# A change to a kernel

A Trainium2 kernel in raw Bass. Each change is traced through the code before it is run; then its result is given, and at the end why.

## The inputs

From the reference program:

~~~python
D_MODEL = 1024
BATCH = 1
SEQ = 512
DEPTH = 1
HEAD_DIM = 64
GRID_W = 64
NA_HEADS = 8
NA_WIN_ROWS = 8
NA_WIN_COLS = 16
NA_QCOL_BLOCK = 16
NA_KCOL_BLOCK = NA_QCOL_BLOCK + NA_WIN_COLS
DIL_CONFIGS = ((128, 1), (512, 4), (2048, 16))
DIL_HEADS_PER_GROUP = 4
DIL_N_GROUPS = len(DIL_CONFIGS)
DIL_QBLOCK = 64
ROT_DIM = HEAD_DIM // 4
ROPE_THETA = 500000.0
NA_WIDTH = NA_HEADS * HEAD_DIM
DIL_WIDTH = DIL_N_GROUPS * DIL_HEADS_PER_GROUP * HEAD_DIM
DIL_OUT_WIDTH = DIL_HEADS_PER_GROUP * HEAD_DIM
IN_WIDTH = 3 * NA_WIDTH + 3 * DIL_WIDTH + 2 * D_MODEL
PEER_HEADS = 8
PEER_NKEYS = 128
PEER_NEXPERTS = PEER_NKEYS * PEER_NKEYS
PEER_QDIM = 256
PEER_TOPK = 16
PEER_CHUNK = 256
PLE_DIM = 256
RMS_EPS = 1e-6
DEPTH_2 = 2
CHUNK = 64
N_EVEN = (DEPTH_2 + 1) // 2
N_ODD = DEPTH_2 // 2
DIFF_HEADS = 4
DIFF_HEAD_DIM = 64
DIFF_V_DIM = 2 * DIFF_HEAD_DIM
DIFF_WIDTH = DIFF_HEADS * DIFF_V_DIM
Q_BLOCK = 128
POOL_WINDOWS = (2, 4, 8, 16)
POOL_GROUPS = len(POOL_WINDOWS)
def setup_inputs(seed=0):
    out = dict(first_inputs(seed))
    for name, value in second_inputs(seed + 1).items():
        if name != "x":
            out[name + "_2"] = value
    return out
def setup_inputs(seed=0):
    import zlib
    import numpy as np
    out = dict(_drawn_inputs(seed))
    spreads = {}
    factors = {'qk_norm_dil': 2.931,
     'norm_ple': 3.419,
     'norm_final_2': 8.08,
     'ab_lambda_2': 3.387,
     'ab_subln_2': 5.201,
     'gla_b_gk_2': 3.288,
     'gla_norm_2': 27.522,
     'norm_ffn_2': 3.887}
    for name, (base, spread) in spreads.items():
        noise = np.random.default_rng([zlib.crc32(name.encode()), seed]).standard_normal(out[name].shape)
        drawn = base * np.exp(spread * noise) if base else spread * noise
        out[name] = jnp.asarray(drawn.astype(out[name].dtype))
    for name, factor in factors.items():
        out[name] = (out[name] * factor).astype(out[name].dtype)
    return out
~~~

## The kernel

This version passes the check below. Parts that the changes do not touch are left out, as marked.

~~~python
from contextlib import ExitStack
import concourse.bass as bass
from concourse import mybir
import numpy as np
F32 = mybir.dt.float32
F32R = mybir.dt.float32r
U32 = mybir.dt.uint32
I32 = mybir.dt.int32
ACT = mybir.ActivationFunctionType
ALU = mybir.AluOpType
AX = mybir.AxisListType
P = 128
T = 512
D = 1024
DC = D // P
TT = T // P
# ... lines 17 to 22 left out
NA_BLOCKS = GW // NB_COLS
NA_START = [min(max(j * NB_COLS - 8, 0), GW - NB_WIN) for j in range(NA_BLOCKS)]
NA_SLOT = [0, 1, 1, 0]
NA_OFF = [0, -8, -16]
RPB_PAD = 64
NA0, DIFF0 = 16, 32
DIL_SLOT = [0, 1, 1, 2]
DIL_START = [0, 64, 192, 256]
PH, NK, TOPK = 8, 128, 16
GB = 64
TD = T - P
VR = 12
NA = 16
LAST = NK - DC
ZW, ZN, ZQ = 256, 8, 24
SP0, SP1 = 8, 118
LAM_INIT = 0.8 - 0.6 * 1.0
CH = P
NCH = T // CH
LEVELS = (64, 32, 16, 8, 4, 2, 1)
NL = len(LEVELS)
GH = 4
T_QKD = 0
T_QKNA = 12
T_VD12 = 20
T_VA = 24
T_VD0 = 28
T_GATE = 30
T_OUT = 54
T_QUERY = 62
T_U = 78
T_V = T_U + 128
T_PLE = T_V + 128
T_AB = T_PLE + 10
T_ABO = T_AB + 16
T_F0 = T_ABO + 8
T_GLA = T_F0 + 64
T_GLO = T_GLA + 24
# ... lines 61 to 67 stand in the diff
W_AB = W_PLE + 10
W_F0 = W_AB + 24
W_GLA = W_F0 + 32
W_F1 = W_GLA + 32
H_MIX = 8
H_UP = 24
H_CAT = 48
H_LO = 72
H_NORM = [0, 16, 32, 40, 56, 64, 80, 88]
def raw(n):
    return n - DC * sum(h < n for h in (H_NORM[0], H_NORM[1], H_NORM[2], H_NORM[3], H_CAT, H_NORM[4], H_NORM[5], H_NORM[6]))
X_MIX = 8
X_PEER = X_MIX + DC
X_PLE = X_PEER + DC
X_AB = X_PLE + DC
X_F0 = X_AB + 4 * DC
X_GLA = X_F0 + DC
X_F1 = X_GLA + 4 * DC
QK_BANK = [5, 0, 1, 6, 7]
V_BANK = [5, 4, 0, 1] * 4 + [5, 4, 6, 7]
MS_BANK = [4, 5, 7, 7, 3, 3, 7, 3]
POOL_BANK = [7, 0, 1, 6]
AB_ORDER = [0, 1, 4, 5, 8, 9, 2, 12, 6, 13, 3, 14, 7, 15, 10, 11]
def diff_at(s):
    i, h = divmod(s % 8, 2)
    return i, h + s // 8 * 2
HALVES = [slice(0, 256), slice(256, T)]
C_GAIN = 0
C_QK = 64
C_SUBLN = 68
C_POOL = 69
C_BGK = 73
C_GLAN = 77
C_EPS = 85
C_LAM = 96
C_END = 352
WARM = 24
M_ID, M_D, M_256, M_128, M_64, M_ROT = range(6)
# ... lines 106 to 108 left out
def rounded(n):
    return n + 1 - sum(w <= n for w in WHOLE)
# ... lines 111 to 178 left out
def program(nc, a, out, gates):
    with ExitStack() as ctx:
        sems = {}
        def S(name):
            if name not in sems:
                sems[name] = ctx.enter_context(nc.semaphore(name))
            return sems[name]
# ... lines 186 to 215 left out
        def first_stat(s, e):
            if s < 8:
                u, c = divmod(s, 2)
                return sb12[:, 0, 2 * c + e, u:u + 1], sb12[:, 1, 2 * c + e, u:u + 1]
            if s < NA0:
                j, c = divmod(s - 8, 2)
# ... lines 222 to 227 left out
        class Area:
            def __init__(self, at=0):
                self.at = at
            def take(self, *dims, dt=F32):
                size = int(np.prod(dims))
                if dt is F32R:
                    v = over(arena_at, self.at, [P, *dims], dt)
                    self.at += size
                    return v[tuple(slice(None) for _ in range(len(dims) + 1))]
                v = arena[:, self.at:self.at + size]
                self.at += size
                assert self.at <= ARENA, self.at
                if dt is not F32:
                    v = v.bitcast(dt)
                if len(dims) == 1:
                    return v
                names = "abcd"[:len(dims)]
                left = " ".join(names)
                return v.rearrange(f"p ({left}) -> p {left}", **dict(zip(names[1:], dims[1:])))
        A = Area()
# ... lines 248 to 256 left out
        naT = Area(at_na).take(4, T)
        at_rope = A.at
        rope = A.take(2, T)
        dilT = Area(at_rope).take(2, T)
        assert at_rope == at_na + 4 * T
        cat = Area(at_na).take(6, T)
        cat_high = Area(at_vd).take(6, T, dt=F32R)
        cat_low = Area(at_na).take(6, T, dt=F32R)
        at_bias = A.at
        nabias = A.take(2, 8, 256)
        hu = [Area(at).take(DC, T, dt=F32R) for at in (at_blk, at_bias)]
# ... lines 268 to 271 left out
        A.at = at_work
# ... lines 273 to 278 left out
        sq_high = Area(at_vd).take(2, T, dt=F32R)
        sq_low = over(sq_at, 0, [P, 2, T], F32R)
        m64 = Area(at_na).take(P, dt=F32R)
        assert A.at <= at_work + 6 * T
        A.at = at_work + 6 * T
# ... lines 284 to 290 left out
        mS = Area(0).take(2, DC, T, dt=F32R)
        B = Area(2 * DC * T)
# ... lines 293 to 299 left out
        rows = a["ev"].rearrange("n e c o -> (n e) (c o)")
        gflat = gates.rearrange("b n p t -> (b n p t)")[0:NK * NK * TD]
        gtab = gflat.rearrange("(n p t) -> n p t", p=NK, t=TD)
        gate1 = gflat.rearrange("(n one) -> n one", one=1)
        gzero = gflat.rearrange("(q p n c) -> q p n c", q=ZQ, p=P, c=ZW)
        actS = Area().take(2, 2, 8, T, dt=F32R)
        actE = Area().take(NA, 2, TD, dt=F32R)
        ga = Area(2 * 2 * 8 * T).take(2, T)
        pT = Area(2 * 2 * 8 * T + 2 * T).take(2, T)
        C2 = Area()
        qh = C2.take(2, 2, T)
        ssb = C2.take(PH, 8, P)
        sbk = C2.take(8, P)
        cand = C2.take(4, 256)
        cand2 = C2.take(4, 256)
        oneh = C2.take(2, 64, 16)
        C = Area(2 * P * GB)
        assert C2.at <= C.at
        keys = C.take(2, P)
        iota = C.take(P)
        top = C.take(8, 16)
        tix = C.take(8, 16, dt=U32)
        tixf = C.take(8, 16)
        pos = C.take(64, dt=U32)
        pab = C.take(2, 64, dt=U32)
        pabf = C.take(2, 64)
        choice = C.take(2, TT, 16)
        score = C.take(TT, PH, TOPK)
        gsum = C.take(TT)
        chosen = C.take(TT, P)
        g_at = C.take(TT - 1, P, dt=U32)
        g_atf = C.take(TT - 1, 16)
        gneg = C.take(2, TT, 16)
        tok = C.take(TT)
        s_row = C.take(P, dt=U32)
        s_el = C.take(P, dt=U32)
        s_act = C.take(P)
        at_ch = ARENA - 2 * DC * T
# ... lines 338 to 349 stand in the diff
        esig = E.take(2, T)
        et = E.take(2, T)
        F = Area()
        dq = F.take(4, T)
        dk = F.take(4, T)
        dv = F.take(4, T)
        du = F.take(4, T)
        dot = F.take(4, T)
        poolc = F.take(4, T)
        poolw = F.take(4, P)
        diffm = F.take(T)
        dsc = F.take(3, 2, T)
        dpt = F.take(2, T)
        st2 = F.take(2, 8)
        sumr = F.take(16, 2)
        ptmp = F.take(2, T)
        lam = F.take(8)
        st3 = F.take(16)
        lamp = F.take(2, HD)
        assert F.at <= ARENA - 2 * DC * T
        G = Area()
        lq = G.take(GH, T)
        lk = G.take(GH, T)
        lv = G.take(TT, D)
        at_sg = G.at
        lg = G.take(DC, T)
        lb = G.take(GH, T)
        latt = G.take(TT, GH, P)
        at_lev = G.at
        lqs = G.take(2, GH * T)
        lks = G.take(2, GH * T)
        lev = G.take(NL + 1, P, dt=I32)
        ebl = G.take(GH * NCH)
        at_gw = G.at
        gkw = G.take(8, 16)
        gkwh = G.take(8, 16, dt=F32R)
        gkwl = Area(at_gw).take(8, 16, dt=F32R)
# ... lines 387 to 389 left out
        lz = Area(at_lev).take(4, T)
        la = Area(at_lev + 4 * T).take(4, T)
        loT = Area(at_lev + 8 * T).take(DC, T)
        lsq = Area(at_lev + 6 * T).take(DC, CH)
        lkt = Area(at_gw).take(TT, GH, P)
# ... lines 395 to 398 left out
        def _(sp):
# ... lines 400 to 403 left out
            def tile(n, src):
                if n >= RING:
                    sp.wait_ge(S("tile_done"), n - RING + 1)
# ... lines 407 to 432 left out
            def pack_in(r):
                k, i = divmod(r, PACK)
# ... lines 435 to 439 left out
            def pack_out(r):
                k, i = divmod(r, PACK)
# ... lines 442 to 484 left out
            for e in range(2):
                for n in range(2):
                    for c in range(2):
                        q = 4 * n + 2 * c + e
                        sp.dma_start(g_row[e * HD:(e + 1) * HD, n, c, :],
                                     shares[q:q + 1, :].to_broadcast([HD, T])).then_inc(S("st_moved"), 16)
            sp.wait_ge(S("zeroed"), 1)
            for q in range(ZQ):
                tile(T_GATE + RING + q, a["w"][T_GATE + RING + q])
                sp.dma_start(gzero[q], zero[:, :].unsqueeze(1).to_broadcast([P, NK * NK * TD // (ZQ * P * ZW), ZW]))\
# ... lines 495 to 502 left out
            tiles(T_QUERY + 6, T_U, T_QUERY + 6)
            def act_in(k, n):
                sp.dma_start(va_in[:, k % 4, 0:TD], acts[bass.ds(n, 1), :, 0:TD].rearrange("n p t -> p (n t)"))\
                    .then_inc(S(f"a_in{k % 4}"), 16)
                sp.dma_start(gtile[:, k % 4, 0:TD], gtab[bass.ds(n, 1)].rearrange("n p t -> p (n t)"))\
                    .then_inc(S(f"a_in{k % 4}"), 16)
            def act_out(k):
                sp.wait_ge(S("e_read"), k + 1)
                sp.dma_start(acts[k], ua[:, k % 4, :]).then_inc(S(f"a_out{k % 4}"), 16)
            def down(layer, g, c):
                return a["w2"][layer, 8 * g:8 * g + 8, :, c, :].rearrange("k p o -> p k o")
            for k in range(NK):
                tile(T_U + k, a["eu"][k])
                if k >= 4:
                    act_out(k - 4)
            for t in range(TT - 1):
                sp.wait_ge(S(f"g_put{t}"), 16 * PH * TOPK)
# ... lines 520 to 522 left out
            def out_tile(g, r):
                n = T_V + r
                sp.wait_ge(S("tile_done"), g * 16 + (n - RING + 1))
# ... lines 526 to 587 left out
        def _(gp):
# ... lines 589 to 601 left out
            def keep(n):
                gp.wait_ge(S(f"w{n % RING}"), 16 * (n // RING + 1))
                gp.wait_ge(S("w_split"), n)
                gp.sem_inc(S("w_split"), 1)
            gp.memset(zero[:, :], 0.0).then_inc(S("zeroed"), 1)
            gp.wait_ge(S("half_high"), 1)
            gp.tensor_tensor(rlow[:, 0, 0:4, :], ring[:, 0, 0:4, :], rhigh[:, 0, 0:4, :].bitcast(F32),
                             ALU.subtract).then_inc(S("half_split"), 1)
            gp.wait_ge(S("w_high"), 1)
            gp.tensor_tensor(rlow[:, 0, 4:8, :], ring[:, 0, 4:8, :], rhigh[:, 0, 4:8, :].bitcast(F32),
                             ALU.subtract).then_inc(S("w_split"), 1)
            for n in range(1, RING - 1):
                split(n, n)
            def square_low(i):
                gp.wait_ge(S("qk_high"), i + 1)
                gp.tensor_tensor(sq_low[:, i % 2, :], sq[:, i % 2, :], sq_high[:, i % 2, :].bitcast(F32), ALU.subtract)\
                    .then_inc(S("qk_low"), 1)
            gp.wait_ge(S("eps_done"), 1)
            for i in range(20):
                v = sq[:, i % 2, :]
                gp.wait_ge(S("qk_sq"), i + 1)
                gp.tensor_tensor(v, v, eps_v, ALU.add).then_inc(S("qk_eps"), 1)
                if i >= 1:
                    square_low(i - 1)
                splits(RING - 1 + i, RING + i)
            square_low(19)
            splits(RING + 19, T_GATE)
            for o in range(DC):
                splits(T_GATE + 3 * o, T_GATE + 3 * o + 3)
            splits(T_OUT, T_QUERY)
            splits(T_QUERY, U_LOW)
            gp.wait_ge(S("table_zero"), 16 * ZQ)
            for h in range(PH):
                gp.wait_ge(S("gate_done"), h + 1)
                for t in range(TT - 1):
                    if h >= 1:
                        gp.wait_ge(S(f"g_put{t}"), 16 * TOPK * h)
# ... lines 639 to 645 stand in the diff
                    gp.wait_ge(S("sp_fma"), j - VR + 1)
                gp.indirect_dma_start(vrow[j % VR], None, rows,
                                      bass.IndirectOffsetOnAxis(ap=s_row[:, j:j + 1], axis=0))\
                    .then_inc(S(f"vrow{j // 2 % (VR // 2)}"), 16)
            def pick_act(j):
                if j % 16 == 0 and j >= 32:
                    gp.wait_ge(S("sp_mul"), j // 16 - 1)
                gp.indirect_dma_start(s_act[:, j:j + 1], None, acts1,
                                      bass.IndirectOffsetOnAxis(ap=s_el[:, j:j + 1], axis=0))\
                    .then_inc(S(f"s_act{j // 16 % 2}"), 16)
            gp.wait_ge(S("s_listed"), 4)
            for j in range(6):
                fetch_row(j)
            for e in range(4):
                gp.wait_ge(S(f"a_out{e}"), 16 * 32)
            for i in range(4):
                pick_act(i)
            gp.wait_ge(S("tile_done"), T_V)
            for i in range(6):
                fetch_row(6 + i)
                pick_act(4 + 2 * i)
                pick_act(5 + 2 * i)
            for r in range(RING, NK):
                picks = list(range(acts_picked(r - 1), acts_picked(r)))
                fetches = list(range(max(VR, rows_fetched(r - 1)), rows_fetched(r)))
                for i in range(max(len(picks), len(fetches))):
                    if i < len(picks):
                        pick_act(picks[i])
                    if i < len(fetches):
                        fetch_row(fetches[i])
            gp.wait_ge(S("w_split"), T_PLE)
            for half in range(2):
                keep(T_PLE + 5 * half)
                splits(T_PLE + 5 * half + 1, T_PLE + 5 * half + 5)
            splits(T_AB, T_AB + 10)
            gp.wait_ge(S("pool_in"), 48)
            n = 0
            for gi in range(4):
# ... lines 684 to 689 left out
                for lvl in range(gi + 1):
# ... lines 691 to 693 left out
                    gp.tensor_tensor(d2[:, w:T], src[:, w:T], src[:, 0:T - w], ALU.add).then_inc(S("pool_a"), 1)
# ... lines 695 to 717 left out
        def _(pe):
# ... lines 719 to 731 left out
            def linear(n, bank, h=hS, hwait=None, middle=None):
# ... lines 733 to 740 left out
                m.then_inc(S("tile_done"), 1)
# ... lines 742 to 750 left out
            def tokens_of(t):
                return slice(t * P, (t + 1) * P)
# ... lines 753 to 761 left out
            for c in range(DC):
# ... lines 763 to 770 left out
                if c == DC - 1:
                    m.then_inc(S("tile_done"), 1)
            def value(n):
                k, t = divmod(n, TT)
# ... lines 775 to 781 left out
                if t == TT - 1:
                    pe.wait_ge(S("v_done"), n + 1)
                    pe.sem_inc(S("tile_done"), 2)
# ... lines 785 to 791 left out
            for i in range(22):
# ... lines 793 to 805 left out
                k, r = divmod(i - 9, PACK)
# ... lines 807 to 836 left out
            def na_scores(s):
                j, c = divmod(s - NA0, 4)
# ... lines 839 to 844 left out
            def block_scores(s):
                j, c = divmod(s - 8, 2)
                for e in range(2):
                    q = slice(e * HD, (e + 1) * HD)
# ... lines 849 to 851 left out
            def class_scores(s):
                u, c = divmod(s, 2)
                for g in (1, 2):
                    for e in range(2):
                        q = slice(e * HD, (e + 1) * HD)
# ... lines 857 to 869 left out
            def first_out(s):
# ... lines 871 to 877 left out
                for half in range(2):
                    for e in range(2):
                        if s < 8:
                            u, c = divmod(s, 2)
                            h = 2 * c + e
                            v = vd12[:, u, half * 256 + h * HD:half * 256 + (h + 1) * HD]
                        elif s < NA0:
                            j, c = divmod(s - 8, 2)
# ... lines 886 to 889 left out
                        else:
                            j, c = divmod(s - NA0, 4)
# ... lines 892 to 922 left out
            for o in range(DC):
# ... lines 924 to 935 left out
                m.then_inc(S("tile_done"), 1)
# ... lines 937 to 941 left out
            for i in range(PH + 1):
                if i < PH:
# ... lines 944 to 964 left out
            def up(n, e, g=0, step=0, h=hS):
# ... lines 966 to 971 left out
                m.then_inc(S("tile_done"), 1)
            def down(n, e, x, half, g=0, step=0):
# ... lines 974 to 981 left out
                m.then_inc(S("tile_done"), 1)
            pe.wait_ge(S("s_copied"), 7)
            pe.wait_ge(S("h_done"), H_UP + 8)
            for k in range(NK):
                up(T_U + k, k)
            def expert(k, g=0, step=0):
# ... lines 988 to 990 left out
                for c in (4, 5, 6, 7, 0, 1, 2, 3):
                    if k == 0 and c == 0 and not step:
                        pe.wait_ge(S("e_read"), NK)
                    m = three(pb[:, c, 0:TD], rhigh[:, n % RING, c, :], rlow[:, n % RING, c, :],
                              actE[:, k % NA, 0, :], actE[:, k % NA, 1, :], k == 0 and not step, False)
                m.then_inc(S("tile_done"), 1)
            def rows_turned(c):
                for y in s_sum:
                    mm(pb[:, c, TD:T], y[:, c * P:(c + 1) * P], mat(M_ID), start=False, stop=False)
            def last_experts(c):
# ... lines 1001 to 1003 left out
                for k in range(DC):
                    m = three(pb[:, c, 0:TD], rhigh[:, n % RING, k, :], rlow[:, n % RING, k, :],
                              actE[:, (LAST + k) % NA, 0, :], actE[:, (LAST + k) % NA, 1, :], False, k == DC - 1)
                m.then_inc(S("tile_done"), 1)
            pe.wait_ge(S("s_copied"), PH)
# ... lines 1009 to 1022 left out
            for half in range(2):
# ... lines 1024 to 1029 left out
                m.then_inc(S("tile_done"), 1)
# ... lines 1031 to 1042 left out
            def diff_value(n, bank, chunks=range(DC)):
# ... lines 1044 to 1048 left out
                if n % TT == TT - 1:
                    pe.wait_ge(S("dv_done"), n + 1)
                    pe.sem_inc(S("tile_done"), 2)
# ... lines 1052 to 1066 left out
            def beside(i):
# ... lines 1068 to 1073 left out
                elif i < 9:
# ... lines 1075 to 1081 left out
                    if i == 8:
                        m.then_inc(S("tile_done"), 1)
# ... lines 1084 to 1086 left out
                else:
                    n, half = divmod(i, 2)
# ... lines 1089 to 1142 left out
            for o in range(DC):
                if o < 4:
                    abo_half(o, range(4)).then_inc(S("tile_done"), 1)
# ... lines 1146 to 1148 left out
            def last_down(n, x):
# ... lines 1150 to 1168 left out
                part(1, range(4, 8)).then_inc(S("tile_done"), 1)
# ... lines 1170 to 1197 left out
            for n in range(4 * TT):
# ... lines 1199 to 1208 left out
                if n % TT == TT - 1:
                    pe.wait_ge(S("lv_done"), n + 1)
                    pe.sem_inc(S("tile_done"), 2)
# ... lines 1212 to 1218 left out
            for n in range(NL + 1):
# ... lines 1220 to 1228 left out
                for t in range(TT):
                    for h in range(GH):
                        at = slice(h * T + t * P, h * T + (t + 1) * P)
# ... lines 1232 to 1268 left out
            def glo_half(o, half):
                w = slot(T_GLO + o)
                at = slice(half * 2 * CH, (half + 1) * 2 * CH)
# ... lines 1272 to 1278 left out
                if half == 1:
                    m.then_inc(S("tile_done"), 1)
# ... lines 1281 to 1309 left out
        def _(sc):
# ... lines 1311 to 1357 left out
            for i in range(22):
                if i < 20:
                    sc.wait_ge(S("tile_done"), T_QKD + i + 1)
# ... lines 1361 to 1378 left out
                if 2 <= i < 18:
                    e, c = divmod(i - 2, DC)
# ... lines 1381 to 1444 left out
            def gate_exp(h):
                sc.wait_ge(S("gate_neg"), h + 1)
                sc.activation(gneg[:, h % 2, :, :], gneg[:, h % 2, :, :], ACT.Exp).then_inc(S("gate_exp"), 1)
            for i in range(PH + 1):
                if i < PH:
                    for half in range(2):
                        parts(T_QUERY + 2 * i + half + 3)
                        sc.wait_ge(S("tile_done"), T_QUERY + 2 * i + half + 1)
                        if i >= 2:
                            sc.wait_ge(S("s_done"), i - 1)
                        sc.activation(qh[:, i % 2, half, :], pb[:, (0, 6)[i % 2] + half, :], ACT.Copy)\
                            .then_inc(S("q_copied"), 1)
                        if i == 1:
                            for c in range(4 * half, 4 * half + 4):
                                high(H_UP + c, hS[:, 0, c, :], sq[:, c % 2, :])
                if i == 1:
                    sc.wait_ge(S("r_turned"), 48)
                if i >= 1:
                    s = i - 1
                    sc.wait_ge(S("s_done"), s + 1)
                    b0 = 2 + 2 * (s % 2)
                    for t in range(TT):
                        m = sc.activation(ssb[:, s, t:2 * TT:TT, :], pb[:, b0:b0 + 2, t * P:(t + 1) * P], ACT.Identity,
                                          scale=r_col[:, t:t + 1])
                    m.then_inc(S("s_copied"), 1)
                if i == 6:
                    gate_exp(0)
            def gelu(k):
                parts(T_U + k + 3)
                sc.wait_ge(S("tile_done"), T_U + k + 1)
                if k >= 4:
                    sc.wait_ge(S(f"a_out{k % 4}"), 16 * (k // 4))
                sc.activation(ua[:, k % 4, :], pb[:, k % 4, :], ACT.Gelu).then_inc(S("e_read"), 1)
            def act_high(e, half, k, g=0, step=0):
                sc.wait_ge(S("e_raw"), g * step + (e + 1))
                sc.activation(actS[:, half, 0, k, :], std[:, k % 2, :], ACT.Copy).then_inc(S("e_high"), 1)
            def gated_high(k, g=0, step=0):
                sc.wait_ge(S("e_raw"), g * step + (k + 1))
                if k >= NA:
                    sc.wait_ge(S("tile_done"), g * step + (T_V + k - NA + 1))
# ... lines 1485 to 1493 stand in the diff
            for r in range(8):
                parts(T_V + r + 3)
                gated_high(8 + r)
            with sc.Fori(0, 6) as g:
                for r in range(8, 24):
                    m = T_V + r + 3
                    part(m % RING, g * 64 + 16 * (m // RING + 1))
                    gated_high(8 + r, g, 16)
            made[0] = T_V + 107
            for r in range(104, NK):
                parts(T_V + r + 3)
                if r < 120:
                    gated_high(8 + r)
                if r >= 120:
                    plain(2, r - 120, X_PEER, hS)
            def norm_plain(k, x0, t0):
                for c in range(DC):
                    parts(t0 - 5 + c)
                    plain(k, c, x0, hF)
                mean_root(k)
            def hidden(t0, e0, k_next, x_next):
                for i, (kind, j) in enumerate(ffn_tiles()):
                    parts(min(t0 + i + 3, T_END - 1))
                    if kind == "v":
                        if j >= 24:
                            if k_next == 5:
                                plain(5, j - 24, x_next, hS)
                            elif j < 31:
                                square(k_next, j - 24, x_next)
                        continue
                    e, k = e0 + j, j % 8
                    sc.wait_ge(S("e_read"), e + 1)
                    sc.wait_ge(S("e_act"), e - 1)
                    sc.activation(std[:, j % 2, :], ga[:, j % 2, :], ACT.Square).then_inc(S("e_raw"), 1)
                    if k >= 1:
                        act_high(e - 1, j // 8 % 2, k - 1)
                    if k == 7:
# ... lines 1531 to 1553 left out
            def between(i):
                if i in (2, 4, 6, 9):
                    j = min(i // 2 - 1, 3)
                    sc.wait_ge(S("tile_done"), T_AB + 8 + 2 * j)
# ... lines 1558 to 1660 left out
            for n in range(NL + 1):
                if n + 1 < NL:
                    level_exp(n + 1)
                sc.wait_ge(S("tile_done"), T_GLA + 16 + n + 1)
# ... lines 1665 to 1679 left out
            def high_piece(i):
                c, n0, n1 = pieces[i]
                at = slice(c * CH, (c + 1) * CH)
# ... lines 1683 to 1708 left out
        def _(ve):
# ... lines 1710 to 1717 left out
            def sum_square(k, c):
# ... lines 1719 to 1721 left out
                ve.tensor_tensor(sq_sum, sq_sum, sq[:, c % 2, :], ALU.add).then_inc(S("sq_added"), 1)
# ... lines 1723 to 1737 left out
            ve.tensor_scalar(eps_v, pb[:, MS_BANK[0], :], EPS, EPS, ALU.add, ALU.mult).then_inc(S("eps_done"), 1)
            ve.reciprocal(r0, r0).then_inc(S("rstd_done"), 1)
            ve.wait_ge(S("tables_in"), 32)
            def turn_pack(k):
# ... lines 1742 to 1748 left out
                ve.tensor_tensor(x, x, y, ALU.add).then_inc(S("rope_step"), 1)
            for i in range(20):
# ... lines 1751 to 1772 left out
                k, r = divmod(i - 7, PACK)
# ... lines 1774 to 1790 left out
            def smax_of(parts):
                for dst, src, mask, low in parts:
                    m = ve.tensor_tensor_reduce(dst, src, mask, -1.0, 3e38, ALU.add, ALU.min, low)
                m.then_inc(S("at_max"), 1)
            def first_mask(s, e):
# ... lines 1796 to 1799 left out
                j, c = divmod(s - NA0, 4)
# ... lines 1801 to 1818 left out
            def first_outp(s):
                z = pb[:, 6 + s % 2, 0:P]
                if s < 8:
                    u, c = divmod(s, 2)
                    return ve.tensor_copy(dilT[:, c, u:T:4], z)
                if s < NA0:
                    j, c = divmod(s - 8, 2)
# ... lines 1826 to 1828 left out
                j, c = divmod(s - NA0, 4)
# ... lines 1830 to 1835 left out
            def dil_shares(i):
# ... lines 1837 to 1843 left out
                if i == NA0 + 9:
# ... lines 1845 to 1849 left out
                    ve.tensor_tensor(z12, low[:, 1, :], high[:, 1, :], ALU.add).then_inc(S("dil_stat"), 1)
# ... lines 1851 to 1860 left out
                if i == 34:
                    ve.wait_ge(S("dil_stat"), 10)
                    ve.tensor_tensor(dilT, dilT, o0, ALU.add).then_inc(S("dil_stat"), 1)
# ... lines 1864 to 1882 left out
            def merge(o, to):
                b0 = (o % 2) * 4
                if o == 0:
                    ve.wait_ge(S("rstd_done"), 1)
                for e in range(2):
                    ve.wait_ge(S("tile_done"), T_GATE + 3 * o + e + 1)
                    ve.tensor_tensor(sig[:, o % 2, e, :], pb[:, b0 + e, :], r0, ALU.mult).then_inc(S("g_scaled"), 1)
                ve.wait_ge(S("tile_done"), T_GATE + 3 * o + 3)
                ve.wait_ge(S("sig_done"), 2 * o + 2)
                ve.tensor_tensor(mt[:, o % 2, :, :], pb[:, b0 + 2:b0 + 4, :], sig[:, o % 2, :, :], ALU.mult)\
                    .then_inc(S("own_step"), 1)
                ve.wait_ge(S("own_step"), 36 + o + 1)
                return ve.tensor_tensor(to, mt[:, o % 2, 0, :], mt[:, o % 2, 1, :], ALU.add)
            split(H_MIX, merge, sq, lambda c: c, mS)
            def add_x(c, bank):
                return ve.tensor_tensor(xT[:, c, :], pb[:, bank, :], xT[:, c, :], ALU.add)\
                    .then_inc(S("x_upd"), 1)
            for o in range(DC):
                if o >= 2:
                    sum_square(1, o - 1)
                ve.wait_ge(S("tile_done"), T_OUT + o + 1)
                add_x(o, o % 4)
                if o >= 1:
                    low_plain(1, o - 1, hF)
            low_plain(1, 7, hF)
            sum_square(1, 7)
            invert_root(1)
            split(H_UP,
                  lambda c, to: ve.scalar_tensor_tensor(to, xT[:, c, :], col(C_GAIN + 8 + c), r_row,
                                                        ALU.mult, ALU.mult),
                  sq, lambda c: c, hS)
            def weight_low(n):
                ve.wait_ge(S("w_high"), rounded(n))
                ve.tensor_tensor(rlow[:, n % RING, :, :], ring[:, n % RING, :, :], rhigh[:, n % RING, :, :].bitcast(F32),
                                 ALU.subtract).then_inc(S("w_split"), 1)
            lowered = [U_LOW]
            def low_next():
# ... lines 1920 to 1941 stand in the diff
                                            ALU.add, tok[:, t:t + 1])
            m.then_inc(S("tok_done"), 1)
            ve.wait_ge(S("tok_done"), 1)
            for i in range(PH):
                s1 = ssb[:, i, :, :]
                ve.wait_ge(S("s_copied"), i + 1)
                if i >= 1:
                    ve.wait_ge(S("tk_step"), 4 * i)
                for f in range(8):
                    m = ve.max(top[:, f, 0:8], s1[:, f, :])
                m.then_inc(S("tk_max"), 1)
                low_beside(i, 0)
                ve.wait_ge(S("tk_max"), 4 * i + 1)
                for f in range(8):
                    ve.max_index(tix[:, f, 0:8], top[:, f, 0:8], s1[:, f, :])
                    m = ve.match_replace(sbk[:, f, :], top[:, f, 0:8], s1[:, f, :], -3e38)
                m.then_inc(S("tk_step"), 1)
                low_beside(i, 1)
                ve.wait_ge(S("tk_step"), 4 * i + 1)
                for f in range(8):
                    m = ve.max(top[:, f, 8:16], sbk[:, f, :])
                m.then_inc(S("tk_max"), 1)
                low_beside(i, 2)
                ve.wait_ge(S("tk_max"), 4 * i + 2)
                for f in range(8):
                    m = ve.max_index(tix[:, f, 8:16], top[:, f, 8:16], sbk[:, f, :])
                m.then_inc(S("tk_step"), 1)
                ve.tensor_tensor(cand.rearrange("p t (a b) -> p t a b", b=16),
                                 top[:, 0:4, :].unsqueeze(3).to_broadcast([P, 4, 16, 16]),
                                 top[:, 4:8, :].unsqueeze(2).to_broadcast([P, 4, 16, 16]), ALU.add)\
                    .then_inc(S("tk_step"), 1)
# ... lines 1973 to 1978 stand in the diff
                ve.tensor_copy(tixf, tix).then_inc(S("tk_step"), 1)
                ve.wait_ge(S("tk_step"), 4 * i + 3)
                for t in range(TT):
                    m = ve.max(score[:, t, i, 0:8], cand[:, t, :])
                m.then_inc(S("tk_max"), 1)
                ve.wait_ge(S("tk_max"), 4 * i + 3)
                for t in range(TT):
                    ve.max_index(pos[:, t * 16:t * 16 + 8], score[:, t, i, 0:8], cand[:, t, :])
                    m = ve.match_replace(cand2[:, t, :], score[:, t, i, 0:8], cand[:, t, :], -3e38)
                m.then_inc(S("pick_step"), 1)
                low_beside(i, 4)
                ve.wait_ge(S("pick_step"), 6 * i + 1)
                for t in range(TT):
                    m = ve.max(score[:, t, i, 8:16], cand2[:, t, :])
                m.then_inc(S("tk_max"), 1)
                ve.wait_ge(S("tk_max"), 4 * i + 4)
                for t in range(TT):
                    m = ve.max_index(pos[:, t * 16 + 8:t * 16 + 16], score[:, t, i, 8:16], cand2[:, t, :])
                m.then_inc(S("pick_step"), 1)
                low_beside(i, 5)
                ve.wait_ge(S("pick_step"), 6 * i + 2)
                ve.tensor_tensor(gneg[:, i % 2, :, :], score[:, :, i, :], score[:, :, i, 0:1].to_broadcast([P, TT, 16]),
                                 ALU.subtract).then_inc(S("gate_neg"), 1)
                ve.tensor_scalar(pab[:, 0, :], pos, 4, None, ALU.logical_shift_right)
                ve.tensor_scalar(pab[:, 1, :], pos, 15, None, ALU.bitwise_and).then_inc(S("pick_step"), 1)
                ve.wait_ge(S("pick_step"), 6 * i + 3)
                ve.tensor_copy(pabf, pab).then_inc(S("pick_step"), 1)
                ve.wait_ge(S("pick_step"), 6 * i + 4)
                if i >= 1:
                    ve.wait_ge(S("sel_done"), 2 * i)
                for e in range(2):
                    m = ve.tensor_tensor(oneh[:, e, :, :], pabf[:, e, :].unsqueeze(2).to_broadcast([P, 64, 16]),
                                         iota[:, 0:16].unsqueeze(1).to_broadcast([P, 64, 16]), ALU.is_equal)
                m.then_inc(S("pick_step"), 1)
                low_beside(i, 6)
                ve.wait_ge(S("pick_step"), 6 * i + 5)
                for e in range(2):
                    v = oneh[:, e, :, :].rearrange("p (t k) j -> p t k j", k=16)
                    m = ve.tensor_tensor(v, v, tixf[:, 4 * e:4 * e + 4, :].unsqueeze(2)
                                         .to_broadcast([P, 4, 16, 16]), ALU.mult)
                m.then_inc(S("pick_step"), 1)
                ve.wait_ge(S("pick_step"), 6 * i + 6)
                if i >= 1:
                    ve.wait_ge(S("at_step"), 3 * i)
                for e in range(2):
                    ve.tensor_reduce(choice[:, e, :, :], oneh[:, e, :, :].rearrange("p (t k) j -> p t k j", k=16),
                                     AX.X, ALU.add).then_inc(S("sel_done"), 1)
                low_beside(i, 7)
                ve.wait_ge(S("sel_done"), 2 * i + 2)
                picks = slice(i * TOPK, (i + 1) * TOPK)
                ve.scalar_tensor_tensor(chosen[:, :, picks], choice[:, 0, :, :], float(NK), choice[:, 1, :, :],
                                        ALU.mult, ALU.add).then_inc(S("at_step"), 1)
                ve.wait_ge(S("at_step"), 3 * i + 1)
                ve.scalar_tensor_tensor(g_atf, chosen[:, 0:TT - 1, picks], float(TD),
                                        tok[:, 0:TT - 1].unsqueeze(2).to_broadcast([P, TT - 1, 16]),
# ... lines 2034 to 2040 stand in the diff
                                    ALU.mult, ALU.add).then_inc(S("s_listed"), 1)
            ve.wait_ge(S("s_listed"), 2)
            ve.tensor_copy(s_el, flat).then_inc(S("s_listed"), 1)
            ve.wait_ge(S("gate_done"), PH)
            ve.sem_inc(S("s_listed"), 1)
            def act_low(e, half, k, g=0, step=0):
                ve.wait_ge(S("e_high"), g * step + (e + 1))
                ve.tensor_tensor(actS[:, half, 1, k, :], std[:, k % 2, :], actS[:, half, 0, k, :].bitcast(F32),
                                 ALU.subtract).then_inc(S("e_act"), 1)
            def gated_low(k):
                ve.wait_ge(S("e_high"), k + 1)
                ve.tensor_tensor(actE[:, k % NA, 1, :], std[:, k % 2, 0:TD], actE[:, k % NA, 0, :].bitcast(F32),
                                 ALU.subtract).then_inc(S("e_act"), 1)
            def gated(e, g=0):
                ve.wait_ge(S(f"a_in{e % 4}"), g * 128 + 32 * (e // 4 + 1))
                if e >= 2:
                    ve.wait_ge(S("e_act"), g * 16 + (e - 1))
                ve.tensor_tensor(std[:, e % 2, 0:TD], va_in[:, e % 4, 0:TD], gtile[:, e % 4, 0:TD], ALU.mult)\
                    .then_inc(S("e_raw"), 1)
            def add_down(n, x, g=0, step=0):
                ve.wait_ge(S("tile_done"), g * step + (n + 1))
                ve.wait_ge(S("x_upd"), g * step + (x - 7))
                add_x((x - X_MIX) % 8, 4 + (x - X_MIX) % 4)
            def add_row(j):
                if j % 16 == 0:
                    at = slice(j, j + 16)
                    ve.wait_ge(S(f"s_act{j // 16 % 2}"), 256 * (j // 32 + 1))
                    ve.tensor_tensor(s_act[:, at], s_act[:, at], s_mul[:, at], ALU.mult).then_inc(S("sp_mul"), 1)
                    ve.wait_ge(S("sp_mul"), j // 16 + 1)
                y = s_sum[j % 2]
                if j % 2 == 0:
                    ve.wait_ge(S(f"vrow{j // 2 % (VR // 2)}"), 32 * (j // VR + 1))
                if j < 2:
                    ve.tensor_scalar(y, vrow[j % VR], s_act[:, j:j + 1], None, ALU.mult).then_inc(S("sp_fma"), 1)
                else:
                    ve.wait_ge(S("sp_fma"), j - 1)
                    ve.scalar_tensor_tensor(y, vrow[j % VR], s_act[:, j:j + 1], y, ALU.mult, ALU.add)\
                        .then_inc(S("sp_fma"), 1)
            while lowered[0] < T_V:
                low_next()
            for k in range(8):
# ... lines 2082 to 2084 left out
                if k % 2:
                    low_next()
# ... lines 2087 to 2089 left out
            for r in range(NK):
# ... lines 2091 to 2100 left out
                if r >= LAST:
                    ve.wait_ge(S("tile_done"), T_V + r + 1)
# ... lines 2103 to 2108 left out
            for o in range(DC):
                ve.wait_ge(S("tile_done"), T_PLE + 2 + o + (o >= 4))
# ... lines 2111 to 2115 left out
                ve.tensor_tensor(xT[:, o, :], xT[:, o, :], et[:, o % 2, :], ALU.add).then_inc(S("x_upd"), 1)
# ... lines 2117 to 2123 left out
            for e in range(2):
                l0 = C_LAM + 2 * e * HD
                m = ve.tensor_tensor_reduce(lamp[:, e, :], small[:, l0:l0 + HD], small[:, l0 + HD:l0 + 2 * HD],
                                            1.0, 0.0, ALU.mult, ALU.add, lam[:, e:e + 1])
# ... lines 2128 to 2131 left out
            ve.tensor_scalar(lam[:, 5:6], lam[:, 4:5], -LAM_INIT, None, ALU.add).then_inc(S("own_step"), 1)
            ve.wait_ge(S("own_step"), 54)
            def qk_out(n, bank):
                head = AB_ORDER[n]
                ve.wait_ge(S("tile_done"), T_AB + n + 1)
# ... lines 2137 to 2155 left out
            def diff_prob(s):
# ... lines 2157 to 2163 left out
                return ve.scalar_tensor_tensor(v1, v2, st2[:, s % 2, 6:7], v1, ALU.mult, ALU.add)
            def diff_scale():
# ... lines 2166 to 2168 left out
                for i in range(4):
                    v = dot[:, i, :].rearrange("p (h v) -> p h v", v=P)
                    ve.tensor_tensor(v, v, st3[:, 4 * i:4 * i + 4].unsqueeze(2).to_broadcast([P, 4, P]), ALU.mult)\
# ... lines 2172 to 2180 left out
            for i in range(4):
                at = slice(i * P, (i + 1) * P)
# ... lines 2183 to 2185 left out
            def ffn(k, layer, t0, x0, bank0):
                for o in range(DC):
                    if o >= 2:
                        sum_square(k, o - 1)
                    ve.wait_ge(S("tile_done"), t0 - DC + o + 1)
# ... lines 2191 to 2196 left out
                for i, (kind, j) in enumerate(ffn_tiles()):
# ... lines 2198 to 2207 left out
                    ve.wait_ge(S("tile_done"), t0 + i + 1)
# ... lines 2209 to 2221 left out
            for i in range(8):
# ... lines 2223 to 2228 left out
                ve.wait_ge(S("tile_done"), T_GLA + i + 1)
# ... lines 2230 to 2234 left out
            for h in range(GH):
                m = ve.tensor_scalar(la[:, h, :], pb[:, h, :], col(C_BGK + h), 0.0, ALU.add, ALU.min)
# ... lines 2237 to 2244 left out
            for h in range(GH):
                m = ve.tensor_tensor_scan(lb[:, h, :], scan, la[:, h, :], 0.0, ALU.mult, ALU.add)
# ... lines 2247 to 2252 left out
            ve.tensor_tensor(lks[:, 0, :].rearrange("p (n w) -> p n w", w=CH),
                             lbc[:, :, CH - 1:CH].to_broadcast([P, GH * NCH, CH]), lbc, ALU.subtract)\
# ... lines 2255 to 2260 left out
            def level(n):
# ... lines 2262 to 2266 left out
                mask = lev[:, n, :].unsqueeze(1).to_broadcast([P, GH, P])
# ... lines 2268 to 2271 left out
            for n in range(NL):
# ... lines 2273 to 2276 left out
                ref = b[:, :, 0, w - 1:w].to_broadcast([P, GH * T // (2 * w), w])
# ... lines 2278 to 2299 left out
            def state_step(c):
# ... lines 2301 to 2304 left out
                for h in range(GH):
                    m = ve.scalar_tensor_tensor(state[(c + 1) % 2][:, h, :], state[c % 2][:, h, :], ebl[:, h * NCH + c:h * NCH + c + 1],
                                                pb[:, (2 if c else 4) + h // 2, (h % 2) * 256:(h % 2 + 1) * 256],
                                                ALU.mult, ALU.add)
                m.then_inc(S("state_done"), 1)
            def scale_piece(i):
# ... lines 2311 to 2313 left out
                return ve.tensor_tensor(v, v, r.unsqueeze(2).to_broadcast([P, (n1 - n0) // 2, 2, CH]), ALU.mult)
            def low_piece(i):
                c, n0, n1 = pieces[i]
                at = slice(c * CH, (c + 1) * CH)
# ... lines 2318 to 2323 left out
            def scaled(c):
# ... lines 2325 to 2329 left out
                ve.sem_inc(S("lo_scaled"), 1)
# ... lines 2331 to 2348 left out
            def last_add(h):
                at = HALVES[h]
                ve.tensor_tensor(xT[:, DC - 1, at], pb[:, 7 - 7 * h, at], xT[:, DC - 1, at], ALU.add)\
# ... lines 2352 to 2366 left out
            ve.wait_ge(S("tile_done"), T_END)
# ... lines 2368 to 2411 left out
    at = np.arange(P)
# ... lines 2413 to 2442 left out
~~~

## The check

Each version is built for the chip and then run in the instruction-level simulator with its race detector on. The run must end, and the outputs must be finite and agree with the reference within bounds. A version can fail by a data race, a semaphore race, a deadlock, NaN or inf, wrong values, a read of memory that it has not written, or a refusal by the build. The simulator fills memory that was never written with NaN and refuses most reads of bytes that still belong to an earlier tile.

## Change 1, to the kernel above

~~~diff
--- before.py
+++ after.py
@@ -61,7 +61,8 @@
 T_F1 = T_GLO + 8
 T_END = T_F1 + 64
 U_LOW = T_U + 2
-LOWS_1, LOWS = 4, 8
+LOWS = [0, 4, 8, 9, 9, 10, 10, 11]
+EXP_AT = [U_LOW - T_U - 3 + sum(LOWS[:h]) + max(0, min(LOWS[h], 10) - 2) for h in range(PH)]
 W_QKNA, W_QKD = 0, 8
 W_VA, W_VD12 = 20, 24
 W_PLE = T_U
@@ -338,12 +339,15 @@
         assert C.at <= at_ch
         s_mul = score[:, TT - 1, :, :].rearrange("p h k -> p (h k)")
         C.at = at_ch
-        va_in = C.take(4, T)
-        gtile = C.take(4, T)
+        at_ua = C.at
+        ua = C.take(4, T)
+        at_same = C.at
+        va_in = C.take(4, TD)
+        gtile = C.take(4, TD)
         vrow = [Area(NA * 2 * TD + 1024 * i).take(1024) for i in range(4)] + [C.take(1024) for i in range(2)] +\
             [over(hs_at, 1024 * i, [P, 1024], F32)[:, :] for i in range(6)]
-        at_ua = C.at
-        ua = C.take(4, T)
+        same = Area(at_same).take(TT - 1, TOPK, (PH - 1) * TOPK)
+        g_sum = Area(at_same + (TT - 1) * TOPK * (PH - 1) * TOPK).take(TT - 1, P)
         s_sum = [Area(2 * P * GB).take(1024), Area(at_ua).take(1024)]
         hF = Area(ARENA - 2 * DC * T).take(2, DC, T, dt=F32R)
         E = Area()
@@ -639,7 +643,7 @@
                     for k in range(TOPK):
                         n = h * TOPK + k
                         gp.indirect_dma_start(gate1, bass.IndirectOffsetOnAxis(ap=g_at[:, t, n:n + 1], axis=0),
-                                              score[:, t, h, k:k + 1], None, compute_op=ALU.add)\
+                                              g_sum[:, t, n:n + 1] if h else score[:, t, 0, k:k + 1], None)\
                             .then_inc(S(f"g_put{t}"), 16)
             def fetch_row(j):
                 if j >= VR:
@@ -1485,9 +1489,8 @@
                 sc.activation(actE[:, k % NA, 0, :], std[:, k % 2, 0:TD], ACT.Copy).then_inc(S("e_high"), 1)
             for k in range(NK):
                 gelu(k)
-                h, r = divmod(k - LOWS_1 + LOWS, LOWS)
-                if r == 0 and h < PH:
-                    gate_exp(h)
+                if k in EXP_AT[1:]:
+                    gate_exp(EXP_AT.index(k))
                 if k >= 125:
                     for e in ((0, 1), (2, 3), (4, 5, 6, 7))[k - 125]:
                         gated_high(e)
@@ -1920,22 +1923,47 @@
                 weight_low(lowered[0])
                 lowered[0] += 1
             def low_beside(i, at):
-                if i == 0:
-                    return
-                if i == 1 and at < 8 - LOWS_1:
+                if not 8 - min(LOWS[i], 8) <= at < max(LOWS[i], 8):
                     return
                 if lowered[0] == U_LOW:
                     ve.wait_ge(S("w_split"), U_LOW)
                 low_next()
+            def same_experts(h):
+                before = slice(0, h * TOPK)
+                ve.wait_ge(S("tile_done"), T_U)
+                ve.tensor_tensor(same[:, :, :, before],
+                                 chosen[:, 0:TT - 1, h * TOPK:(h + 1) * TOPK].unsqueeze(3)
+                                 .to_broadcast([P, TT - 1, TOPK, h * TOPK]),
+                                 chosen[:, 0:TT - 1, before].unsqueeze(2).to_broadcast([P, TT - 1, TOPK, h * TOPK]),
+                                 ALU.is_equal).then_inc(S("same_step"), 1)
+            def gate_total(h, i):
+                before, own = slice(0, h * TOPK), slice(h * TOPK, (h + 1) * TOPK)
+                ve.wait_ge(S("same_step"), 3 * h - 2)
+                v = same[:, :, :, before]
+                g = score.rearrange("p t h k -> p t (h k)")[:, 0:TT - 1, :]
+                ve.tensor_tensor(v, v, g[:, :, before].unsqueeze(2).to_broadcast([P, TT - 1, TOPK, h * TOPK]), ALU.mult)\
+                    .then_inc(S("same_step"), 1)
+                if i < PH:
+                    low_beside(i, 8)
+                ve.wait_ge(S("same_step"), 3 * h - 1)
+                ve.tensor_reduce(g_sum[:, :, own], v, AX.X, ALU.add).then_inc(S("same_step"), 1)
+                if i < PH:
+                    low_beside(i, 9)
+                ve.wait_ge(S("same_step"), 3 * h)
+                ve.wait_ge(S("gate_sum"), 3 * h + 3)
+                ve.tensor_tensor(g_sum[:, :, own], g_sum[:, :, own], g[:, :, own], ALU.add).then_inc(S("gate_done"), 1)
             def gate_scale(h):
                 ve.wait_ge(S("gate_exp"), h + 1)
                 g = gneg[:, h % 2, :, :]
                 ve.tensor_reduce(gsum, g, AX.X, ALU.add).then_inc(S("gate_sum"), 1)
-                ve.wait_ge(S("gate_sum"), 2 * h + 1)
+                ve.wait_ge(S("gate_sum"), 3 * h + 1)
                 ve.reciprocal(gsum, gsum).then_inc(S("gate_sum"), 1)
-                ve.wait_ge(S("gate_sum"), 2 * h + 2)
+                ve.wait_ge(S("gate_sum"), 3 * h + 2)
                 ve.tensor_tensor(score[:, :, h, :], g, gsum.unsqueeze(2).to_broadcast([P, TT, 16]), ALU.mult)\
-                    .then_inc(S("gate_done"), 1)
+                    .then_inc(S("gate_sum"), 1)
+                if h == 0:
+                    ve.wait_ge(S("gate_sum"), 3)
+                    ve.sem_inc(S("gate_done"), 1)
             ve.wait_ge(S("tables_in"), 64)
             for t in range(TT):
                 m = ve.tensor_tensor_reduce(sbk[:, t, :], mat(M_ID), iota, 1.0, float(t * P), ALU.mult,
@@ -1973,6 +2001,8 @@
                 low_beside(i, 3)
                 if i >= 1:
                     gate_scale(i - 1)
+                if i >= 2:
+                    gate_total(i - 1, i)
                 ve.wait_ge(S("tk_step"), 4 * i + 2)
                 if i >= 1:
                     ve.wait_ge(S("pick_step"), 6 * i)
@@ -2034,7 +2064,12 @@
                                         ALU.mult, ALU.add).then_inc(S("at_step"), 1)
                 ve.wait_ge(S("at_step"), 3 * i + 2)
                 ve.tensor_copy(g_at[:, :, picks], g_atf).then_inc(S("at_step"), 1)
+                if i >= 1:
+                    same_experts(i)
+                low_beside(i, 10)
             gate_scale(PH - 1)
+            low_next()
+            gate_total(PH - 1, PH)
             flat = tixf.rearrange("p f k -> p (f k)")
             ve.tensor_copy(s_row, chosen[:, TT - 1, :]).then_inc(S("s_listed"), 1)
             ve.scalar_tensor_tensor(flat, chosen[:, TT - 1, :], float(T), tok[:, TT - 1:TT].to_broadcast([P, P]),
~~~

### Trace

1. The hunks.
- Constants: `LOWS` becomes a list and `EXP_AT` is new.
- Areas: `ua` moves to `at_ch`. `va_in` and `gtile` shrink to `[4, TD]`. `same` and `g_sum` are new at `at_same`. `s_sum[1]` follows `at_ua`.
- GpSimd: the table put loses `compute_op` and takes its source from `g_sum` for h ≥ 1.
- ScalarE: `gate_exp(h)` is placed after `gelu(EXP_AT[h])`.
- VectorE: a new `low_beside` window, `same_experts`, `gate_total`, `gate_sum` at three per head, semaphore `same_step`, and `gate_done` moved.
- Loop: `gate_total(i - 1, i)` from i = 2, `same_experts(i)` from i = 1, and a tail of `gate_scale`, `low_next`, `gate_total`.

2. Numbers. `sum(LOWS[:h])` is 0, 0, 4, 12, 21, 30, 40, 50. With `U_LOW - T_U - 3` = -1, `EXP_AT` is -1, 1, 9, 18, 27, 37, 47, 57. `PH`, `T_U` and `U_LOW` stand above the line. Head 0's exponent stays at `if i == 6`.

3. Space, in floats from `at_ch` (8192 remain to ARENA).
- `ua` 0–2048, `va_in` 2048–3584, `gtile` 3584–5120, `vrow[4]` and `vrow[5]` 5120–7168.
- `same` takes 3·16·112 = 5376, so 2048–7424. `g_sum` takes 384, so 7424–7808.
- The end is 384 floats (1536 bytes) short of ARENA, so it fits.

4. These bytes are also `hF`. Does PE still read `hF` when `same` or `ua` is written? `low_plain(1, …, hF)` fills its low half ahead of the query tiles, which end at index T_U - 1. `same_experts` holds `ve.wait_ge(S("tile_done"), T_U)`, and matmuls complete in program order. `gelu(0)` waits for T_U + 1. Both writes follow the query tiles.

5. Who overwrites `same` and `g_sum`?
- `vrow[4..5]` overlap only `same`. `fetch_row` starts after `s_listed` 4, which VectorE raises after `gate_done` ≥ PH. That increment comes from the last add of `gate_total(7)`, behind `same_step` 21, so the reduce over `same` is finished.
- `va_in` and `gtile` overlap only `same`. SP waits for `g_put{t}` ≥ 16·PH·TOPK for every t, and head 7's puts follow `gate_done` 8. The lines right after that wait, 520-522, are left out; the printed order puts the loads behind it.
- `g_sum`, read by puts in flight, is not overlapped by `vrow`: 7168 < 7424.

6. `s_sum[1]` now lies on `ua` at the start of the area. Could `add_row(1)` write while an `acts` store still reads `ua`? GpSimd waits for all four `a_out` at 16·32 before `pick_act`, and `add_row(0)` waits for the 16 picks. The stores are done.

7. Arithmetic of the totals. A plain put of head h overwrites the entry with its own gate plus every earlier gate of the same expert.
- Head 0 puts raw gates, after `table_zero`.
- Head h waits for `g_put{t}` ≥ 16·TOPK·h, the full count of earlier heads, so the last writer of a shared entry carries the whole sum.
- Within one put, the 128 partitions are 128 tokens, so its indices differ. Across k in one head, the experts are distinct candidate pairs. The Trainium skill's DMA page warns that a repeated destination keeps one writer; none arises here.
- `chosen` is float up to 16383, so `is_equal` is exact. Row t = 3 stays unsummed and feeds `s_mul` alone.

8. `same_step`: `same_experts(1)` gives 1; `gate_total(1, 2)` waits 1, gives 2, waits 2, gives 3, waits 3. `same_experts(2)` gives 4, and `gate_total(2, 3)` waits 3·2-2 = 4. Head 7 runs 19, 20, 21. The comparison rewrites `same` only after the preceding `gate_total` has waited 3(h-1). These VectorE read-after-writes are all fenced, as the skill's VectorE page requires.

9. `gate_sum`: head h gives 3h+1, 3h+2, 3h+3, with waits at 3h+1 and 3h+2, then 3h+3 in `gate_total`; head 0 waits 3 itself. Is `score` of earlier heads complete when the multiply reads `g[:, :, before]`? For h = 1 head 0's wait covers it; for h = 5 `gate_total(4)` waited 15. The same waits release `gsum` and `gneg[:, h % 2]` for reuse. `score` of head h is read only after 3h+3.

10. Are inputs of `same_experts(i)` fenced? The own columns of `chosen` carry at_step 3i+1, and VectorE has waited 3i+1 and 3i+2.

11. `gate_done`: head 0 is a `sem_inc` behind the wait on `gate_sum` 3, and heads 1–7 come from the add, for 8 in all. Does the put also see `g_at`? The copy precedes these ops on VectorE, a strict FIFO; the add of heads 1–7 retires behind it, and for head 0 so does the multiply that raises `gate_sum` to 3, which VectorE waits for before the `sem_inc`. For h = 7 the copy precedes `same_experts(7)`, whose result is waited on. Closed.

12. Deadlock between the lows and the exponents. After `gelu(EXP_AT[h])`, rounded tiles reach T_U + EXP_AT[h] + 3, which allows min(LOWS[h],10) - 1 lows in head h. Lows before `gate_neg`:
- h = 1: at 4, 5, so 2 of 3.
- h = 2: 0..5, so 6 of 7.
- h = 3, 4: plus 8, so 7 of 8.
- h = 5, 6, 7: plus 8 and 9, so 8 of 9.
None exceeds. Conversely, `gelu(57)` needs tile T_U+57, the 56th low; head 7 has made 58 by then. `gelu(9)` needs the 8th; head 2 has made 10. `gate_scale(h-1)` in head h waits for an exponent whose `gelu` needs only lows of head h-1 or earlier.

13. Are all lows made? 61 in the heads, one in the tail at T_U+63, rounded in `gelu(60)` after the last exponent; the `while` does the other 64.

14. Legality: each new operand is SBUF fp32 with three free dims, like the existing `cand` add. The reduce goes `[P,3,16,16h]` to `[P,3,16]`. `va_in` and `gtile` uses slice `0:TD`, which the new width holds.

15. Forecast: no fault follows from the printed lines. The riskiest new access is `same` over `hF` while query tiles may be running, closed by `ve.wait_ge(S("tile_done"), T_U)`; next is the exponent placement, closed by the count in step 12. It should pass.

Verdict before the run: it passes the check (chance of passing: 85 in 100).

### Result

The version passed the check. It also gave the right result on a Trainium2 chip.

## Why change 1 passed

A near version deadlocked:

~~~text
DeadlockException: Deadlock detected!
simulate(): machine quiescent with 12 timeline(s) still parked — deadlock:
  Core 0: DVE waits for ACT, ACT waits for DVE.
  The program has branches, so an instruction said to be still to come may never run.
  Core 0: DVE is stuck at I-22498 (TensorTensor, kernel.py:1919): w_high (Sem151) is 117 and must be >= 118. ACT I-19118 (Activation, kernel.py:1327) would add 1, but comes 1 instruction after I-19116, where ACT is stuck; 328 more instructions would add to it.
[cut]
~~~

From that version to this one:

~~~diff
--- before.py
+++ after.py
@@ -63,5 +63,5 @@
 U_LOW = T_U + 2
 LOWS = [0, 4, 8, 9, 9, 10, 10, 11]
-EXP_AT = [U_LOW - T_U - 3 + sum(LOWS[:h]) + max(0, min(LOWS[h], 8) - 2) for h in range(PH)]
+EXP_AT = [U_LOW - T_U - 3 + sum(LOWS[:h]) + max(0, min(LOWS[h], 10) - 2) for h in range(PH)]
 W_QKNA, W_QKD = 0, 8
 W_VA, W_VD12 = 20, 24
~~~

ScalarE issues its work in order, and the change places `gate_exp(h)` after `gelu(EXP_AT[h])`. It waits there for `gate_neg`, while VectorE cannot raise `gate_neg` for head h until its lows have found their `w_high`. By the code, the tiles rounded by then leave min(LOWS[h], 10) - 1 lows for head h.

Lows needed before `gate_neg`, against lows allowed, are 2 of 3 in head 1, 6 of 7 in head 2, 7 of 8 in heads 3 and 4, and 8 of 9 in heads 5 to 7. Heads 5 to 7 need eight because `gate_total` adds `low_beside(i, 8)` and `low_beside(i, 9)`.

With `min(LOWS[h], 8)` the allowance is 7 from head 2 on. Heads 3 and 4 fit exactly; head 5 needs 8. `EXP_AT[5]` becomes 35, so rounding stops at tile T_U + 38 = 116. The eighth low of head 5 is the 38th overall, tile 117. The message agrees: `w_high` "is 117 and must be >= 118". ACT's stuck instruction is likely the wait in `gate_exp(5)`; the message does not name its semaphore. The `min(LOWS[h], 10)` in `EXP_AT` moves that call to `gelu(37)`. The rule comes from the code's counts.

The trace in hindsight. The forecast was right. Step 12 decided it: its table of lows before each exponent is the count on which the near version fails, and it recounts correctly, as do the sum of 61 and the 64 left in step 13. No step that the forecast rests on is false, but two sentences are too wide. The last one of step 9 holds for the scaled gates only: `max_index`, `match_replace` and the `gate_neg` subtraction read the raw `score` of head h earlier. In step 14 the operands of the last add in `gate_total` and the output of the reduce have two free dims, not three. That rounding reaches T_U + EXP_AT[h] + 3 inclusive rested on `parts`, whose body is left out; `made[0] = T_V + 107` and the message's 117 support it. Step 5 leaned on printed order across omitted lines, and step 11 on queue order for `g_at`; the run's race detector reported nothing on either, and the chip gave the right result.

To carry over. When a change adds work ahead of a signal on one engine and places the waiter at a computed position in another engine's in-order stream, count per iteration the items needed before the signal against the items the waiter's engine has already supplied. Here one head with 8 needed and 7 supplied stopped the near version.
